# Conformer branch: shifted convolution outputs with LayerNorm sums gathered as the convolution proceeds, statistics moved into the attention loop, and an engine choice for the output-projection weights

A Trainium2 kernel in Tile, reviewed for correctness before it was run.

## The reference

~~~python
import jax, jax.numpy as jnp
from jax import lax
import numpy as np
D_MODEL = 1024
BATCH = 1
SEQ = 512
DEPTH = 1
CONV_DIM = 1024
CONV_KERNEL = 31
CONV_PAD = (CONV_KERNEL - 1) // 2
N_HEADS = 16
N_KV_HEADS = 4
HEAD_DIM = 64
ATTN_DIM = N_HEADS * HEAD_DIM
KV_DIM = N_KV_HEADS * HEAD_DIM
WINDOW = 128
BLOCK = 128
NEG_INF = -1e30
N_BRANCH = 2
IN_DIM = 2 * CONV_DIM + ATTN_DIM + 2 * KV_DIM + N_BRANCH * D_MODEL
PEER_HEADS = 8
PEER_KEY_DIM = 256
PEER_HALF = PEER_KEY_DIM // 2
N_KEYS = 128
N_EXPERTS = N_KEYS * N_KEYS
PEER_TOPK = 16
TOKEN_CHUNK = 128
EPS = 1e-6
kernel_name = "hybrid_conformer_swa_peer_block"
def rmsnorm(x, g):
    xf = x.astype(jnp.float32)
    y = xf * lax.rsqrt(jnp.mean(xf * xf, axis=-1, keepdims=True) + EPS)
    return (y * g.astype(jnp.float32)).astype(x.dtype)
def layernorm(x, g, b):
    xf = x.astype(jnp.float32)
    mu = jnp.mean(xf, axis=-1, keepdims=True)
    var = jnp.mean(jnp.square(xf - mu), axis=-1, keepdims=True)
    y = (xf - mu) * lax.rsqrt(var + EPS)
    return (y * g.astype(jnp.float32) + b.astype(jnp.float32)).astype(x.dtype)
def conformer_conv(a_in, dw_w, dw_b, ln_g, ln_b, w_pw):
    u = a_in[..., :CONV_DIM] * jax.nn.sigmoid(a_in[..., CONV_DIM:])
    u = lax.conv_general_dilated(
        u, dw_w[:, None, :], window_strides=(1,), padding=[(CONV_PAD, CONV_PAD)],
        dimension_numbers=('NWC', 'WIO', 'NWC'), feature_group_count=CONV_DIM) + dw_b
    u = layernorm(u, ln_g, ln_b)
    u = jax.nn.silu(u)
    return u @ w_pw
def windowed_gqa(q, k, v, sink):
    b, s = q.shape[0], q.shape[1]
    nb = s // BLOCK
    grp = N_HEADS // N_KV_HEADS
    span = BLOCK + 2 * WINDOW
    kp = jnp.pad(k, ((0, 0), (WINDOW, WINDOW), (0, 0), (0, 0)))
    vp = jnp.pad(v, ((0, 0), (WINDOW, WINDOW), (0, 0), (0, 0)))
    qb = q.reshape(b, nb, BLOCK, N_KV_HEADS, grp, HEAD_DIM).transpose(1, 0, 2, 3, 4, 5)
    slopes = jnp.exp2(-8.0 * jnp.arange(1, N_HEADS + 1, dtype=jnp.float32) / N_HEADS)
    slopes = slopes.reshape(N_KV_HEADS, grp)
    r = jnp.arange(BLOCK)[:, None]
    c = jnp.arange(span)[None, :]
    dist = jnp.abs(r + WINDOW - c)
    bias = -slopes[:, :, None, None] * dist.astype(jnp.float32)[None, None]
    in_window = dist <= WINDOW
    sink_f = sink.astype(jnp.float32).reshape(N_KV_HEADS, grp)[None, :, :, None]
    scale = HEAD_DIM ** -0.5
    def block_fn(args):
        i, qi = args
        start = i * BLOCK
        ks = lax.dynamic_slice_in_dim(kp, start, span, axis=1)
        vs = lax.dynamic_slice_in_dim(vp, start, span, axis=1)
        key_pos = start - WINDOW + jnp.arange(span)
        valid = in_window & ((key_pos >= 0) & (key_pos < s))[None, :]
        logits = jnp.einsum('bqkgd,bskd->bkgqs', qi, ks).astype(jnp.float32) * scale + bias
        logits = jnp.where(valid, logits, NEG_INF)
        m = jnp.maximum(logits.max(-1), sink_f)
        p = jnp.exp(logits - m[..., None])
        denom = p.sum(-1) + jnp.exp(sink_f - m)
        o = jnp.einsum('bkgqs,bskd->bqkgd', p, vs.astype(jnp.float32))
        o = o / denom.transpose(0, 3, 1, 2)[..., None]
        return o.astype(q.dtype)
    out = lax.map(block_fn, (jnp.arange(nb), qb))
    return out.transpose(1, 0, 2, 3, 4, 5).reshape(b, s, ATTN_DIM)
def peer_ffn(h, w_query, sub_keys, expert_u, expert_v):
    b, s, d = h.shape
    hc_all = h.reshape((b * s) // TOKEN_CHUNK, TOKEN_CHUNK, d)
    def chunk_fn(hc):
        q = (hc @ w_query).reshape(TOKEN_CHUNK, PEER_HEADS, 2, PEER_HALF)
        sc = jnp.einsum('thpd,pnd->thpn', q, sub_keys).astype(jnp.float32)
        vals, idx = lax.top_k(sc, PEER_TOPK)
        cand = vals[:, :, 0, :, None] + vals[:, :, 1, None, :]
        cand_idx = idx[:, :, 0, :, None] * N_KEYS + idx[:, :, 1, None, :]
        cand = cand.reshape(TOKEN_CHUNK, PEER_HEADS, PEER_TOPK * PEER_TOPK)
        cand_idx = cand_idx.reshape(TOKEN_CHUNK, PEER_HEADS, PEER_TOPK * PEER_TOPK)
        top_s, pos = lax.top_k(cand, PEER_TOPK)
        expert_idx = jnp.take_along_axis(cand_idx, pos, axis=-1)
        gate = jax.nn.softmax(top_s, axis=-1)
        u = expert_u[expert_idx]
        act = jax.nn.gelu(jnp.einsum('thkd,td->thk', u, hc).astype(jnp.float32), approximate=False)
        vv = expert_v[expert_idx]
        return jnp.einsum('thk,thkd->td', (gate * act).astype(hc.dtype), vv)
    return lax.map(chunk_fn, hc_all).reshape(b, s, d)
def setup_inputs(seed: int = 0) -> dict:
    key = jax.random.key(seed)
    ks = jax.random.split(key, 18)
    f32 = jnp.float32
    nrm = lambda k, shape, sc: jax.random.normal(k, shape, f32) * sc
    return {
        "x": nrm(ks[0], (BATCH, SEQ, D_MODEL), 1.0),
        "norm1_g": 1.0 + nrm(ks[1], (DEPTH, D_MODEL), 0.02),
        "w_in": nrm(ks[2], (DEPTH, D_MODEL, IN_DIM), D_MODEL ** -0.5),
        "conv_dw_w": nrm(ks[3], (DEPTH, CONV_KERNEL, CONV_DIM), CONV_KERNEL ** -0.5),
        "conv_dw_b": nrm(ks[4], (DEPTH, CONV_DIM), 0.02),
        "conv_ln_g": 1.0 + nrm(ks[5], (DEPTH, CONV_DIM), 0.02),
        "conv_ln_b": nrm(ks[6], (DEPTH, CONV_DIM), 0.02),
        "conv_w_pw": nrm(ks[7], (DEPTH, CONV_DIM, D_MODEL), CONV_DIM ** -0.5),
        "attn_sink": nrm(ks[8], (DEPTH, N_HEADS), 0.5),
        "attn_w_o": nrm(ks[9], (DEPTH, ATTN_DIM, D_MODEL), ATTN_DIM ** -0.5),
        "w_out": nrm(ks[10], (DEPTH, D_MODEL, D_MODEL), D_MODEL ** -0.5),
        "norm2_g": 1.0 + nrm(ks[11], (DEPTH, D_MODEL), 0.02),
        "peer_w_query": nrm(ks[12], (DEPTH, D_MODEL, PEER_HEADS * PEER_KEY_DIM), D_MODEL ** -0.5),
        "peer_sub_keys": nrm(ks[13], (DEPTH, 2, N_KEYS, PEER_HALF), PEER_HALF ** -0.5),
        "peer_u": nrm(ks[14], (DEPTH, N_EXPERTS, D_MODEL), D_MODEL ** -0.5),
        "peer_v": nrm(ks[15], (DEPTH, N_EXPERTS, D_MODEL), 0.25),
        "final_g": 1.0 + nrm(ks[16], (D_MODEL,), 0.02),
    }
def reference(x, norm1_g, w_in, conv_dw_w, conv_dw_b, conv_ln_g, conv_ln_b, conv_w_pw,
              attn_sink, attn_w_o, w_out, norm2_g, peer_w_query, peer_sub_keys,
              peer_u, peer_v, final_g):
    b, s, d = x.shape
    o_conv = 2 * CONV_DIM
    o_q = o_conv + ATTN_DIM
    o_k = o_q + KV_DIM
    o_v = o_k + KV_DIM
    for l in range(DEPTH):
        h = rmsnorm(x, norm1_g[l])
        z = h @ w_in[l]
        conv_in = z[..., :o_conv]
        q = z[..., o_conv:o_q].reshape(b, s, N_HEADS, HEAD_DIM)
        k = z[..., o_q:o_k].reshape(b, s, N_KV_HEADS, HEAD_DIM)
        v = z[..., o_k:o_v].reshape(b, s, N_KV_HEADS, HEAD_DIM)
        gates = jax.nn.sigmoid(z[..., o_v:].astype(jnp.float32)).astype(x.dtype)
        gates = gates.reshape(b, s, N_BRANCH, d)
        conv_out = conformer_conv(conv_in, conv_dw_w[l], conv_dw_b[l], conv_ln_g[l],
                                  conv_ln_b[l], conv_w_pw[l])
        attn_out = windowed_gqa(q, k, v, attn_sink[l]) @ attn_w_o[l]
        merged = gates[:, :, 0, :] * conv_out + gates[:, :, 1, :] * attn_out
        x = x + merged @ w_out[l]
        h2 = rmsnorm(x, norm2_g[l])
        x = x + peer_ffn(h2, peer_w_query[l], peer_sub_keys[l], peer_u[l], peer_v[l])
    return rmsnorm(x, final_g)
_drawn_inputs = setup_inputs
def setup_inputs(seed=0):
    import zlib
    import numpy as np
    out = dict(_drawn_inputs(seed))
    spreads = {}
    factors = {'norm1_g': 3.9,
     'conv_dw_b': 8.907,
     'conv_ln_g': 14.711,
     'conv_ln_b': 14.968,
     'attn_sink': 48.056,
     'norm2_g': 12.48,
     'final_g': 8.227}
    for name, (base, spread) in spreads.items():
        noise = np.random.default_rng([zlib.crc32(name.encode()), seed]).standard_normal(out[name].shape)
        drawn = base * np.exp(spread * noise) if base else spread * noise
        out[name] = __import__('jax').numpy.asarray(drawn.astype(out[name].dtype))
    for name, factor in factors.items():
        out[name] = (out[name] * factor).astype(out[name].dtype)
    return out
~~~

## The kernel before

This version passed the check below.

Parts that the change does not touch are left out, as marked.

~~~python
from contextlib import ExitStack
import concourse.bass as bass
import concourse.tile as tile
from concourse import mybir
from concourse._compat import with_exitstack
F32 = mybir.dt.float32
F32R = mybir.dt.float32r
F16 = mybir.dt.float16
I32 = mybir.dt.int32
U32 = mybir.dt.uint32
AF = mybir.ActivationFunctionType
OP = mybir.AluOpType
AX = mybir.AxisListType
PSUM = bass.MemoryType.PSUM
P = 128
S = 512
D = 1024
NT = S // P
KD = D // P
TAPS = 31
PAD = 15
NH = 16
HP = 8
TOPK = 16
NKEY = 128
EPS = 1e-6
NB = 3
TB = NB * P
GT = 32
GI = 4
LEAD = 36
TB8 = 8
VB, PB, VR, GB = 4, 3, 2, 5
UQ, UB = 2, 4
LAST = 3
FIRST = 2
RAW = 3
R_BOTH = 2.67
R_ONE = 1.13
GSC = 32768.0
@with_exitstack
def encoder_block(ctx, tc, x, xT, g1, w_in, taps, dwb, lng, lnb, w_pw, sink, w_o, w_out, g2, g2row,
                  w_query, keys, ut, u, v, gfin, out):
    nc = tc.nc
    ACT, DVE, POOL, PE, SP = nc.scalar, nc.vector, nc.gpsimd, nc.tensor, nc.sync
    def f(ap):
        return ap.bitcast(F32)
    def bcast(row, n):
        return bass.AP(tensor=row.tensor, offset=row.offset, ap=[[0, P], [1, n]])
    def split(hi, lo, src, lo_engine):
        ACT.activation(hi, src, AF.Copy)
        lo_engine.tensor_tensor(lo, src, f(hi), op=OP.subtract)
    def mm3(ps, ws, ms, first=True, last=True):
        n = len(ws)
        for i, ((wh, wl), (mh, ml)) in enumerate(zip(ws, ms)):
            PE.matmul(ps, wh, mh, start=first and i == 0, stop=False)
            PE.matmul(ps, wh, ml, start=False, stop=False)
            PE.matmul(ps, wl, mh, start=False, stop=last and i == n - 1)
    const = ctx.enter_context(tc.tile_pool(name="const", bufs=1))
    ident = const.tile([P, P], F32, name="ident")
    ones = const.tile([P, P], F32, name="ones")
    DVE.memset(ident, 0.0)
    POOL.iota(ones, pattern=[[1, P]], base=0, channel_multiplier=-1, allow_small_or_imprecise_dtypes=True)
    DVE.tensor_scalar(ident, ones, 0.0, None, op0=OP.is_equal)
    DVE.memset(ones, 1.0 / D)
    epst = const.tile([P, 1], F32, name="epst")
    DVE.memset(epst, EPS)
    warm = const.tile([P, 1], F32, name="warm")
    big = ctx.enter_context(tc.tile_pool(name="big", bufs=2))
    def bigtile():
        return big.tile([P, KD, S], F32R, name="big")
    def rstd_of(src, sm, scratch):
        ss = sm.tile([P, 1], F32, name="ss")
        ACT.activation(scratch, src, AF.Square, accum_out=ss)
        ACT.activation(ss, ss, AF.Sqrt, scale=1.0 / D, bias=epst)
        rs = sm.tile([P, 1], F32, name="rs")
        DVE.reciprocal(rs, ss)
        return rs
    def scale_row(dst, src, rs):
        DVE.tensor_scalar(dst, src, rs, None, op0=OP.mult)
    def spread(xs, gvec, ps, hi, lo, t0):
        n = len(xs)
        cs = slice(t0 * P, (t0 + n) * P)
        for k in range(KD):
            tp = ps.tile([P, S], F32, name="mm")
            tpf = tp[:, :n * P]
            for i, xn in enumerate(xs):
                PE.transpose(tp[:, i * P:(i + 1) * P], xn[:, k * P:(k + 1) * P], ident)
            ACT.activation(hi[:, k, cs], tpf, AF.Copy, scale=gvec[:, k:k + 1])
            DVE.scalar_tensor_tensor(lo[:, k, cs], tpf, gvec[:, k:k + 1], f(hi[:, k, cs]),
                                     op0=OP.mult, op1=OP.subtract)
    def halves(pool, raw, lo_engine):
        ws, n = [], KD // 2
        for q in range(2):
            hi = pool.tile([P, n, P], F32R, name="whi", bufs=4)
            lo = pool.tile([P, n, P], F32R, name="wlo", bufs=4)
            split(hi, lo, raw[:, q * n:(q + 1) * n, :], lo_engine)
            ws += [(hi[:, k, :], lo[:, k, :]) for k in range(n)]
        return ws
    kc = ExitStack()
    WOE = (POOL, DVE)
    with ExitStack() as fc:
        wst = fc.enter_context(tc.tile_pool(name="wst", bufs=2))
        def weights(src, lo_engine=POOL):
            raw = wst.tile([P, KD, P], F32, name="wraw", bufs=3)
            SP.dma_start(raw.rearrange("p k c -> p (k c)"), src)
            return halves(wst, raw, lo_engine)
        psm = fc.enter_context(tc.tile_pool(name="psm", bufs=2, space=PSUM))
        sm = fc.enter_context(tc.tile_pool(name="sm", bufs=4))
        mc = ExitStack()
        gat = mc.enter_context(tc.tile_pool(name="gat", bufs=1))
        sg = [gat.tile([P, KD, S], F32, name=f"sg{i}") for i in range(2)]
        cpool = mc.enter_context(tc.tile_pool(name="cpool", bufs=1))
        cv = cpool.tile([P, KD, S], F32, name="cv")
        vec = {"g1": const.tile([P, KD], F32, name="g1")}
        hT_hi, hT_lo = bigtile(), bigtile()
        hT = [(hT_hi[:, k, :], hT_lo[:, k, :]) for k in range(KD)]
        def proj(src, rhs, ws=None, lo_engine=POOL, ps=None):
            ws = ws or weights(src, lo_engine)
            ps = psm.tile([P, S], F32, name="mm") if ps is None else ps
            mm3(ps, ws, rhs)
            return ps
        qp = mc.enter_context(tc.tile_pool(name="qp", bufs=1))
        qh = qp.tile([P, KD, S], F32R, name="qh")
        ql = qp.tile([P, KD, S], F32R, name="ql")
        with ExitStack() as ac:
            kvp = ac.enter_context(tc.tile_pool(name="kvp", bufs=1))
            kh = kvp.tile([P, 2, S], F32R, name="kh")
            kl = kvp.tile([P, 2, S], F32R, name="kl")
            vh = kvp.tile([P, NT, 2 * P], F32R, name="vh")
            vl = kvp.tile([P, NT, 2 * P], F32R, name="vl")
            dist = kvp.tile([P, 3 * P], F32, name="dist")
            aw = ac.enter_context(tc.tile_pool(name="aw", bufs=2))
            psa = ac.enter_context(tc.tile_pool(name="psa", bufs=2, space=PSUM))
            glup = ExitStack()
            psc = glup.enter_context(tc.tile_pool(name="psc", bufs=2, space=PSUM))
            gl = glup.enter_context(tc.tile_pool(name="gl", bufs=2))
            xh = [(qh[:, k, :], ql[:, k, :]) for k in range(KD)]
            rsB, ssq = sg[0][:, 0, :], sg[0][:, 1, :]
            sqs = [sg[0][:, 2 + n, :] for n in range(2)]
            gv = vec["g1"]
            def whalf(raw, q, ws):
                n = KD // 2
                hi = wst.tile([P, n, P], F32R, name="whi", bufs=4)
                lo = wst.tile([P, n, P], F32R, name="wlo", bufs=4)
                split(hi, lo, raw[:, q * n:(q + 1) * n, :], POOL)
                ws += [(hi[:, m, :], lo[:, m, :]) for m in range(n)]
            def square(k):
                dst = ssq if k == 0 else sqs[k % 2]
                ACT.activation(dst, cv[:, k, :], AF.Square)
                if k:
                    DVE.tensor_tensor(ssq, ssq, dst, op=OP.add)
            ordered = {mybir.EngineType.Activation, mybir.EngineType.DVE, mybir.EngineType.SP,
                       mybir.EngineType.PE}
            with tc.manual_schedule(engines=ordered):
                raws = [wst.tile([P, KD, P], F32, name="wraw", bufs=3) for _ in range(2)]
# ... lines 157 to 160 left out
                def x_load(q, k, n=1):
                    q.dma_start(cv[:, k:k + n, :], xT[k:k + n].rearrange("k p s -> p k s"))
                ACT.dma_start(gv, g1)
                w_load(SP, 0, 0)
# ... lines 165 to 171 left out
                x_load(SP, 6, 2)
                ACT.activation(warm, epst, AF.Sqrt)
                wa, wg = [], []
                pa0, pg0 = (psm.tile([P, S], F32, name="mm") for _ in range(2))
                for k in range(KD):
                    if k % 4 == 0:
                        whalf(raws[0], k // 4, wa)
                    ACT.activation(qh[:, k, :], cv[:, k, :], AF.Copy, scale=gv[:, k:k + 1])
                    DVE.scalar_tensor_tensor(ql[:, k, :], cv[:, k, :], gv[:, k:k + 1], f(qh[:, k, :]),
                                             op0=OP.mult, op1=OP.subtract)
                    if k % 4 == 0:
                        whalf(raws[1], k // 4, wg)
# ... lines 184 to 189 left out
                ms = psc.tile([P, S], F32, name="ca")
                PE.matmul(ms, ones, ssq, start=True, stop=True)
                ACT.activation(rsB, ms, AF.Sqrt, bias=epst)
                ACT.activation(warm, epst, AF.Sigmoid)
                DVE.reciprocal(rsB, rsB)
            for name, src in (("dwb", dwb), ("lng", lng), ("lnb", lnb), ("g2", g2)):
                vec[name] = const.tile([P, KD], F32, name=name)
                POOL.dma_start(vec[name], src)
            tapt = const.tile([P, KD, TAPS], F32, name="tapt")
            POOL.dma_start(tapt, taps)
            sinkt = const.tile([P, NH], F32, name="sinkt")
            POOL.dma_start(sinkt, bcast(sink, NH))
            keyt = const.tile([P, 2, NKEY], F32, name="keyt")
            POOL.dma_start(keyt, keys)
            def glu_mm(i):
                pool, name = ((psa, "s") if i % 2 else (psm, "mm"))
                return [proj(w_in[j], xh if i < RAW else hT, ps=pool.tile([P, S], F32, name=name)) for j in (i, 8 + i)]
            def glu(i, pp=None):
                pa, pg = pp or glu_mm(i)
                sgm = gl.tile([P, S], F32, name="sgm")
                if i < RAW:
                    with tc.high_priority():
                        DVE.tensor_tensor(sgm, pg, rsB, op=OP.mult)
                    ACT.activation(sgm, sgm, AF.Sigmoid)
                    with tc.high_priority():
                        DVE.tensor_tensor(sgm, sgm, rsB, op=OP.mult)
                else:
                    ACT.activation(sgm, pg, AF.Sigmoid)
                ub = gl.tile([P, S + 2 * PAD], F32, name="ub", bufs=4)
                POOL.memset(ub[:, :PAD], 0.0)
                POOL.memset(ub[:, PAD + S:], 0.0)
                with tc.high_priority():
                    DVE.tensor_tensor(ub[:, PAD:PAD + S], pa, sgm, op=OP.mult)
                return ub
            def conv(pair, ubs):
                accs = [psc.tile([P, S], F32, name="ca") for _ in pair]
                for j in range(TAPS):
                    for i, ub, acc in zip(pair, ubs, accs):
                        if j == 0:
                            DVE.tensor_scalar(acc, ub[:, :S], tapt[:, i, 0:1], vec["dwb"][:, i:i + 1],
                                              op0=OP.mult, op1=OP.add)
                        else:
                            DVE.scalar_tensor_tensor(cv[:, i, :] if j == TAPS - 1 else acc, ub[:, j:j + S],
                                                     tapt[:, i, j:j + 1], acc, op0=OP.mult, op1=OP.add)
            ub0 = glu(0, (pa0, pg0))
            for k in range(KD):
                DVE.scalar_tensor_tensor(cv[:, k, :], cv[:, k, :], gv[:, k:k + 1], rsB, op0=OP.mult, op1=OP.mult)
                split(hT_hi[:, k, :], hT_lo[:, k, :], cv[:, k, :], (DVE, POOL)[k % 2])
            ub01 = [ub0, glu(1)]
            conv((0, 1), ub01)
            ub23 = [glu(2), glu(3)]
            for i in range(2):
                ps = proj(w_in[24 + i], hT)
                with tc.high_priority():
                    split(kh[:, i, :], kl[:, i, :], ps, DVE)
            vps = psa.tile([P, 2, 2, P], F32, name="pt", bufs=2)
            vps2 = psa.tile([P, 2, 2, P], F32, name="pt", bufs=2)
            vt = []
            for i in range(2):
                ps = proj(w_in[26 + i], hT)
                a = aw.tile([P, 4, 3 * P], F32, name="L", bufs=3).rearrange("p a b -> p (a b)")[:, :S]
                ACT.activation(a, ps, AF.Copy)
                vt.append(a)
            for t in range(NT):
                for i in range(2):
                    PE.transpose((vps if t < 2 else vps2)[:, t % 2, i, :], vt[i][:, t * P:(t + 1) * P], ident)
            for j, vp in enumerate((vps, vps2)):
                with tc.high_priority():
                    split(vh[:, 2 * j:2 * j + 2, :], vl[:, 2 * j:2 * j + 2, :],
                          vp.rearrange("p a b c -> p a (b c)"), DVE)
            def qproj(i):
                ps = proj(w_in[16 + i], hT)
                with tc.high_priority():
                    split(qh[:, i, :], ql[:, i, :], ps, DVE)
            def gate(i):
                ps = proj(w_in[28 + i], hT)
                ACT.activation(sg[i // KD][:, i % KD, :], ps, AF.Copy)
            biases = {}
            def make_bias(g):
                bt = aw.tile([P, 4, 3 * P], F32, name="bias", bufs=1)
                for i in range(4):
                    slope = 2.0 ** (-8.0 * (4 * g + i + 1) / NH)
                    ACT.activation(bt[:, i, :], dist, AF.Copy, scale=-8.0 * slope)
                biases[g] = bt
            def attend(g, b):
# ... lines 275 to 280 left out
                L = aw.tile([P, 4, 3 * P], F32, name="L", bufs=3)
                m = sm.tile([P, 4], F32, name="m")
                for i in range(4):
                    s_ps = psa.tile([P, S], F32, name="s")
# ... lines 285 to 287 left out
                    DVE.tensor_tensor_reduce(L[:, i, :n], s_ps[:, :n], biases[g][:, i, c0:c0 + n], 0.125,
                                             sinkt[:, h:h + 1], OP.add, OP.max, m[:, i:i + 1])
                nm = sm.tile([P, 4], F32, name="nm")
                DVE.tensor_scalar(nm, m, -1.0, None, op0=OP.mult)
                es = sm.tile([P, 4], F32, name="es")
                DVE.tensor_tensor(es, sinkt[:, 4 * g:4 * g + 4], m, op=OP.subtract)
                den = sm.tile([P, 4], F32, name="den")
                for i in range(4):
                    ACT.activation(L[:, i, :n], L[:, i, :n], AF.Exp, bias=nm[:, i:i + 1],
                                   accum_out=den[:, i:i + 1])
                ACT.activation(es, es, AF.Exp)
                DVE.tensor_tensor(den, den, es, op=OP.add)
                rd = sm.tile([P, 4], F32, name="rd")
                DVE.reciprocal(rd, den)
                for i in range(4):
                    if i % 2:
                        ACT.activation(L[:, i, :n], L[:, i, :n], AF.Copy, scale=rd[:, i:i + 1])
                    else:
                        DVE.tensor_scalar(L[:, i, :n], L[:, i, :n], rd[:, i:i + 1], None, op0=OP.mult)
                o_ps = pso.tile([P, 4, P], F32, name="o")
                for j in range(k1 - k0):
                    pt = psa.tile([P, 4, P], F32, name="pt", bufs=2)
                    for i in range(4):
                        PE.transpose(pt[:, i, :], L[:, i, j * P:(j + 1) * P], ident)
                    ph = aw.tile([P, S], F32R, name="ph")
                    pl = aw.tile([P, S], F32R, name="pl")
# ... lines 314 to 319 left out
            dtmp = aw.tile([P, 4, 3 * P], F32, name="L", bufs=3)[:, 0, :]
            POOL.iota(dist, pattern=[[-1, 3 * P]], base=P, channel_multiplier=1,
                      allow_small_or_imprecise_dtypes=True)
            tc.keep_in_program_order(DVE.scalar_tensor_tensor(dist, dist, -1.0, dist, op0=OP.mult, op1=OP.max))
            DVE.tensor_scalar(dtmp, dist, float(P), 1e32, op0=OP.is_gt, op1=OP.mult)
            DVE.tensor_tensor(dist, dist, dtmp, op=OP.add)
            gates = [gate_of for k in range(KD) for gate_of in (KD + k, k)]
            def fill(n):
# ... lines 328 to 334 left out
                qproj(i)
            fill(3)
            conv((4, 5), ub45)
            ub67 = [glu(6), glu(7)]
            fill(6)
            conv((6, 7), ub67)
            fill(2)
            glup.close()
            pso = ac.enter_context(tc.tile_pool(name="pso", bufs=1, space=PSUM))
            for g in range(4):
                make_bias(g)
                for b in range(NT):
                    attend(g, b)
                    if b == 1 or (g, b) == (0, 3):
                        fill(1)
            lnp = ac.enter_context(tc.tile_pool(name="lnp", bufs=2))
            ac_hi, ac_lo = bigtile(), bigtile()
            mu_ps = pso.tile([P, S], F32, name="ln")
            for k in range(KD):
                PE.matmul(mu_ps, ones, cv[:, k, :], start=k == 0, stop=k == KD - 1)
            mu = lnp.tile([P, S], F32, name="rs", bufs=1)
            ACT.activation(mu, mu_ps, AF.Copy)
            var = pso.tile([P, S], F32, name="ln")
            for k in range(KD):
                DVE.tensor_tensor(cv[:, k, :], cv[:, k, :], mu, op=OP.subtract)
                sq = lnp.tile([P, S], F32, name="sq")
                ACT.activation(sq, cv[:, k, :], AF.Square)
                PE.matmul(var, ones, sq, start=k == 0, stop=k == KD - 1)
            rs = lnp.tile([P, S], F32, name="rs", bufs=1)
            ACT.activation(rs, var, AF.Sqrt, bias=epst)
            DVE.reciprocal(rs, rs)
            for k in range(KD):
                DVE.tensor_tensor(cv[:, k, :], cv[:, k, :], rs, op=OP.mult)
                act = lnp.tile([P, S], F32, name="act", bufs=2)
                ACT.activation(act, cv[:, k, :], AF.Silu, scale=vec["lng"][:, k:k + 1],
                               bias=vec["lnb"][:, k:k + 1])
                split(ac_hi[:, k, :], ac_lo[:, k, :], act, DVE)
            acT = [(ac_hi[:, k, :], ac_lo[:, k, :]) for k in range(KD)]
            oT = [(qh[:, k, :], ql[:, k, :]) for k in range(KD)]
            def sigmoid(i):
                sgf = sg[i].rearrange("p k s -> p (k s)")
                ACT.activation(sgf, sgf, AF.Sigmoid)
            sigmoid(1)
            for j in range(KD):
                ps = proj(w_o[j], oT, lo_engine=DVE)
                DVE.tensor_tensor(sg[1][:, j, :], ps, sg[1][:, j, :], op=OP.mult)
            sigmoid(0)
        keep = kc.enter_context(tc.tile_pool(name="keep", bufs=1, side="right"))
        smx = kc.enter_context(tc.tile_pool(name="smx", bufs=2, side="right"))
        x1 = [keep.tile([P, D], F32, name=f"x1_{t}") for t in range(NT)]
        for t in range(NT):
            SP.dma_start(x1[t], x[t * P:(t + 1) * P, :])
        mg_hi, mg_lo = qh, ql
        wp0 = fc.enter_context(tc.tile_pool(name="wp0", bufs=1, side="right"))
        def out_weights(pool, hf):
            ws = []
            for k in range(KD):
                raw = wp0.tile([P, 512], F32, name="oraw", bufs=4)
                SP.dma_start(raw, w_out[hf, k])
                hi = pool.tile([P, 512], F32R, name=f"ohi{k}")
                lo = pool.tile([P, 512], F32R, name=f"olo{k}")
                split(hi, lo, raw, WOE[hf])
                ws.append((hi, lo))
            return ws
        def out_half(hf, ws):
            cs = slice(hf * 512, (hf + 1) * 512)
            for t in (1, 2, 3, 0):
                ts = slice(t * P, (t + 1) * P)
                ps = psm.tile([P, S], F32, name="mm")
                mm3(ps, [(mg_hi[:, k, ts], mg_lo[:, k, ts]) for k in range(KD)], ws)
                DVE.tensor_tensor(x1[t][:, cs], ps, x1[t][:, cs], op=OP.add)
                if hf == 1:
                    SP.dma_start(xdram[t * P:(t + 1) * P, :], x1[t])
                    if t:
                        scale_row(x1[t], x1[t], rstd_of(x1[t], smx, psq.tile([P, D], F32, name="junk", bufs=1)))
                        if t == NT - 1:
                            spread(x1[1:], vec["g2"], psq, h2_hi, h2_lo, 1)
        for j in range(KD):
            ps = proj(w_pw[j], acT, lo_engine=DVE)
            a = sg[0][:, j, :]
            DVE.tensor_tensor(a, ps, a, op=OP.mult)
            DVE.tensor_tensor(a, a, sg[1][:, j, :], op=OP.add)
            split(mg_hi[:, j, :], mg_lo[:, j, :], a, DVE)
        w0 = out_weights(wp0, 0)
        out_half(0, w0)
        qc = ExitStack()
        psq = qc.enter_context(tc.tile_pool(name="psq", bufs=2, space=PSUM, side="right"))
        xdram = nc.dram_tensor("x1_dram", [S, D], F32, kind="Internal").ap()
        h2_hi, h2_lo = bigtile(), bigtile()
        mc.close()
        wp1 = fc.enter_context(tc.tile_pool(name="wp1", bufs=1))
        out_half(1, out_weights(wp1, 1))
    psh = ctx.enter_context(tc.tile_pool(name="psh", bufs=2, space=PSUM))
    ust = ctx.enter_context(tc.tile_pool(name="ust", bufs=2))
    hring = ctx.enter_context(tc.tile_pool(name="hring", bufs=LEAD + 2))
    res = ctx.enter_context(tc.tile_pool(name="res", bufs=1))
    gate_w = res.tile([P, NKEY], F32, name="gate_w")
    eidx = res.tile([P, NKEY], I32, name="eidx")
    hdram = nc.dram_tensor("h2_dram", [P, D], F32, kind="Internal").ap()
    sdram = nc.dram_tensor("sc_dram", [P, HP, 2, NKEY], F32, kind="Internal").ap()
    gdram = [nc.dram_tensor(f"gates{t}_dram", [NKEY // GI, P, P // GT, GI, GT], F32, kind="Internal").ap()
             for t in range(NB)]
    hblk = {}
    def u_block(i):
        raw = ust.tile([P, KD, P], F32, name="uraw", bufs=2)
        SP.dma_start(raw.rearrange("p k c -> p (k c)"), ut[i])
        ps = psh.tile([P, TB], F32, name="hps")
        for q in range(UQ):
            n = KD // UQ
            ks = slice(q * n, (q + 1) * n)
            hi = ust.tile([P, n, P], F32R, name="uhi", bufs=UB)
            lo = ust.tile([P, n, P], F32R, name="ulo", bufs=UB)
            split(hi, lo, raw[:, ks, :], POOL)
            mm3(ps, [(hi[:, k, :], lo[:, k, :]) for k in range(n)],
                [(h2_hi[:, q * n + k, P:], h2_lo[:, q * n + k, P:]) for k in range(n)], q == 0, q == UQ - 1)
        hb = hring.tile([P, TB], F32, name="hb")
# ... lines 451 to 453 left out
    with ExitStack() as rc:
        rw = rc.enter_context(tc.tile_pool(name="rw", bufs=1))
        sm = rc.enter_context(tc.tile_pool(name="sm2", bufs=4))
        iotar = rw.tile([P, NKEY], F16, name="iotar")
        POOL.iota(iotar, pattern=[[1, NKEY]], base=0, channel_multiplier=0, allow_small_or_imprecise_dtypes=True)
        iota8 = iotar.rearrange("p (a b) -> p a b", b=2)[:, None].to_broadcast([P, 2 * TB8, NKEY // 2, 2])
        def top16(vout, iout, src):
# ... lines 461 to 463 left out
            rep = sel.tile([P, P], F32, name="rep", bufs=2)
# ... lines 465 to 467 left out
        def topk(t, h, srcs):
            for p in range(2):
                top16(vals[t][:, h, p, :], idxs[t][:, h, p, :], srcs[p])
            cand = sel.tile([P, 112], F32, name="cand", bufs=2)
            for a0, a1, n, o in ((0, 4, TOPK, 0), (4, TOPK, 4, 64)):
                shape = [P, a1 - a0, n]
                POOL.tensor_tensor(cand[:, o:o + (a1 - a0) * n].rearrange("p (a b) -> p a b", b=n),
                                   vals[t][:, h, 0, a0:a1, None].to_broadcast(shape),
                                   vals[t][:, h, 1, None, :n].to_broadcast(shape), op=OP.add)
            top16(topv[t][:, h, :], topi[t][:, h, :], cand)
        nlead = [0]
# ... lines 479 to 483 left out
        HH = HP // 2
        def select(t, q):
            hs = slice(q * HH, (q + 1) * HH)
            nk = HH * TOPK
            bits = sel.tile([P, 5, nk], U32, name="bits")
            tif = topi[t][:, hs, :].rearrange("p h k -> p (h k)")
            for n, (val, op) in enumerate(((4, OP.logical_shift_right), (15, OP.bitwise_and),
                                           (2, OP.logical_shift_right), (3, OP.bitwise_and),
                                           (6, OP.logical_shift_right))):
                DVE.tensor_scalar(bits[:, n, :], tif, val, None, op0=op)
            fa = sel.tile([P, 2, nk], F16, name="fa", bufs=2)
            DVE.scalar_tensor_tensor(fa[:, 0, :], bits[:, 2, :], -12.0, bits[:, 0, :], op0=OP.add, op1=OP.subtract)
            DVE.tensor_tensor(fa[:, 1, :], bits[:, 3, :], bits[:, 1, :], op=OP.subtract)
            DVE.tensor_tensor(fa, fa, bits[:, 4, None, :].to_broadcast([P, 2, nk]), op=OP.mult)
            fd = sel.tile([P, 2, nk, 2], F16, name="fd", bufs=2)
            DVE.tensor_tensor(fd, fa[:, :, :, None].to_broadcast([P, 2, nk, 2]),
                              bits[:, 0:2, :, None].to_broadcast([P, 2, nk, 2]), op=OP.add)
            ixf = sel.tile([P, 2, HH, TOPK], F16, name="ixf", bufs=2)
            DVE.tensor_copy(ixf, idxs[t][:, hs].rearrange("p h s k -> p s h k"))
            oh = sel.tile([P, 2, HH, TOPK, TOPK], F16, name="oh", bufs=2)
# ... lines 504 to 508 left out
            DVE.tensor_tensor(oh3, oh3, ixf.rearrange("p s h a -> p (s h) a")[:, :, None, :]
                              .to_broadcast([P, 2 * HH, TOPK, TOPK]), op=OP.mult)
            DVE.tensor_reduce(ij[t][:, 0:2, hs, :].rearrange("p s h k -> p s (h k)"),
                              oh.rearrange("p s h k a -> p s (h k) a"), AX.X, OP.add)
            ge = ij[t][:, 2, hs, :]
            tv = topv[t][:, hs, :]
            DVE.tensor_tensor(ge, tv, tv[:, :, 0:1].to_broadcast([P, HH, TOPK]), op=OP.subtract)
            ACT.activation(ge, ge, AF.Exp)
            gs = sel.tile([P, HH], F32, name="gs", bufs=2)
            DVE.tensor_reduce(gs, ge, AX.X, OP.add)
            DVE.reciprocal(gs, gs)
            DVE.tensor_tensor(ge, ge, gs[:, :, None].to_broadcast([P, HH, TOPK]), op=OP.mult)
        with qc:
            with tc.tile_pool(name="n2", bufs=1, side="right") as n2:
                g2t = n2.tile([P, D], F32, name="g2t")
                SP.dma_start(g2t, bcast(g2row, D))
                xn = n2.tile([P, D], F32, name="xn")
                scale_row(xn, x1[0], rstd_of(x1[0], smx, psq.tile([P, D], F32, name="junk", bufs=1)))
                spread([xn], vec["g2"], psq, h2_hi, h2_lo, 0)
                DVE.tensor_tensor(xn, xn, g2t, op=OP.mult)
                SP.dma_start(hdram, xn)
            kc.close()
            sel = selc.enter_context(tc.tile_pool(name="sel", bufs=1, side="right"))
            iota16 = sel.tile([P, TOPK], F16, name="iota16")
            POOL.iota(iota16, pattern=[[1, TOPK]], base=0, channel_multiplier=0, allow_small_or_imprecise_dtypes=True)
            own = [(sel if t == 0 else rw) for t in range(NT)]
            vals = [own[t].tile([P, HP, 2, TOPK], F32, name=f"vals{t}") for t in range(NT)]
            idxs = [own[t].tile([P, HP, 2, TOPK], U32, name=f"idxs{t}") for t in range(NT)]
            ij = [own[t].tile([P, 3, HP, TOPK], F32, name=f"ij{t}") for t in range(NT)]
            topv = [own[t].tile([P, HP, TOPK], F32, name=f"topv{t}") for t in range(NT)]
            topi = [own[t].tile([P, HP, TOPK], U32, name=f"topi{t}") for t in range(NT)]
            wst = qc.enter_context(tc.tile_pool(name="wst2", bufs=2))
            qw = qc.enter_context(tc.tile_pool(name="qw", bufs=2))
            pss = qc.enter_context(tc.tile_pool(name="pss", bufs=2, space=PSUM))
            h2T = [(h2_hi[:, k, :], h2_lo[:, k, :]) for k in range(KD)]
            def qproj2(n):
                raw = wst.tile([P, KD, P], F32, name="wraw", bufs=3)
                SP.dma_start(raw.rearrange("p k c -> p (k c)"), w_query[n])
                ws = halves(wst, raw, POOL)
                ps = psq.tile([P, S], F32, name="mm")
                mm3(ps, ws, h2T)
                qt = qw.tile([P, S], F32, name="qt")
                ACT.activation(qt, ps, AF.Copy)
                return qt
            def score(n, qt):
                h, p = divmod(n, 2)
                sp = pss.tile([P, NT, P], F32, name="sc")
                for t in range(NT):
                    PE.matmul(sp[:, t, :], qt[:, t * P:(t + 1) * P], keyt[:, p, :], start=True, stop=True)
                sc = qw.tile([P, NT, P], F32, name="sct", bufs=4)
                ACT.activation(sc, sp, AF.Copy)
                SP.dma_start(sdram[:, h, p], sc[:, 0, :])
                return sc
            qts = {0: qproj2(0)}
            for h in range(HP):
                scs = []
                for p in range(2):
                    n = 2 * h + p
                    if n + 1 < 2 * HP:
                        qts[n + 1] = qproj2(n + 1)
                    scs.append(score(n, qts.pop(n)))
                if h == HP - 1:
                    lead(2)
# ... lines 572 to 575 left out
        gw = rc.enter_context(tc.tile_pool(name="gw", bufs=1))
        stp = rc.enter_context(tc.tile_pool(name="stp", bufs=2))
        psg = rc.enter_context(tc.tile_pool(name="psg", bufs=2, space=PSUM))
        def build(t):
            tp = psg.tile([P, 4, P], F32, name="gp", bufs=4)
            for s in range(3):
                PE.transpose(tp[:, s, :], ij[t][:, s].rearrange("p h k -> p (h k)"), ident)
            def twice(s):
                a = tp[:, s, :].rearrange("p (g t) -> p g t", t=TB8)
                return a[..., None].to_broadcast([P, P // TB8, TB8, 2])
            tt = gw.tile([P, P // TB8, 4, TB8, 2], F16, name="tt", bufs=2)
            for s in range(3):
                ACT.activation(tt[:, :, s], twice(s), AF.Copy, scale=1.0 if s < 2 else GSC)
            DVE.scalar_tensor_tensor(tt[:, :, 3], twice(2), GSC, tt[:, :, 2], op0=OP.mult, op1=OP.subtract)
            tq = psg.tile([P, 512], F32, name="tq", bufs=2)
            ACT.activation(tq, tt.rearrange("p g s t b -> p (g s t b)").bitcast(F32), AF.Copy)
            tqv = tq.bitcast(F16).rearrange("p (g s t b) -> p g s t b", s=4, t=TB8, b=2)
            for c in range(P // GT):
                st = stp.tile([P, NKEY, GT], F32, name="st")
                for q8 in range(GT // TB8):
                    lead(0)
                    n = c * GT + q8 * TB8
                    oij, ohl = (gw.tile([P, 2, TB8, NKEY], F16, name=nm, bufs=2) for nm in ("oij", "ohl"))
# ... lines 599 to 605 left out
                    DVE.tensor_tensor(ohl.rearrange("p s t (a b) -> p s t a b", b=2),
                                      jj[:, None].to_broadcast([P, 2, TB8, NKEY // 2, 2]),
                                      rows(2).rearrange("p (s t) a b -> p s t a b", s=2), op=OP.mult)
                    for q4 in range(TB8 // 4):
                        gp = psg.tile([P, 4, NKEY], F32, name="gp", bufs=4)
                        for k in range(4):
                            m = q4 * 4 + k
                            PE.matmul(gp[:, k, :], ohl[:, 0, m, :], oij[:, 0, m, :], start=True, stop=False)
                            PE.matmul(gp[:, k, :], ohl[:, 1, m, :], oij[:, 0, m, :], start=False, stop=True)
                        o = q8 * TB8 + q4 * 4
                        ACT.activation(st[:, :, o:o + 4], gp.rearrange("p t i -> p i t"), AF.Copy, scale=1.0 / GSC)
                SP.dma_start(gdram[t - 1][:, :, c].rearrange("g j i t -> j g i t"),
                             st.rearrange("p (g i) t -> p g i t", i=GI))
# ... lines 619 to 622 left out
    pacc = ctx.enter_context(tc.tile_pool(name="pacc", bufs=1, space=PSUM))
    accs = [[pacc.tile([P, 512], F32, name=f"acc{t}_{h}") for h in range(2)] for t in range(NB)]
    vst = ctx.enter_context(tc.tile_pool(name="vst", bufs=2))
    dots = res.tile([P, NKEY], F32, name="dots")
    def gather(table, c):
        row = gath.tile([P, D], F32, name="row")
# ... lines 629 to 648 left out
    def v_prep(i):
        if i >= NKEY:
            return
        if i % GI == 0:
            gt = vst.tile([P, TB // GT, GI, GT], F32, name="gt")
# ... lines 654 to 657 left out
        ph = vst.tile([P, TB], F32R, name="ph", bufs=PB)
        pl = vst.tile([P, TB], F32R, name="pl", bufs=PB)
        raw = vst.tile([P, D], F32, name="vraw", bufs=VR)
        SP.dma_start(raw, v[i * P:(i + 1) * P, :])
        hl = vst.tile([P, 2, D], F32R, name="vhl", bufs=VB)
# ... lines 663 to 685 left out
    def finish(t, accum):
        xo = gath.tile([P, D], F32, name="row")
        SP.dma_start(xo, xdram[t * P:(t + 1) * P, :])
        y = ust.tile([P, KD, P], F32, name="uraw", bufs=2).rearrange("p k c -> p (k c)") if t < NB else xo
        ss = res.tile([P, 2], F32, name="ssf", bufs=2)
# ... lines 691 to 695 left out
        rs = res.tile([P, 1], F32, name="rsf", bufs=2)
# ... lines 697 to 703 left out
    def first_topk(h):
        sc0 = sel.tile([P, 2, NKEY], F32, name="sc0", bufs=2)
# ... lines 706 to 709 left out
    NP = len(pre)
# ... lines 711 to 722 left out
    h2tok = vst.tile([P, D], F32, name="h2tok", bufs=1)
    yacc = vst.tile([P, D], F32, name="yacc", bufs=1)
# ... lines 725 to 729 left out
    gath = ctx.enter_context(tc.tile_pool(name="gath", bufs=GB, side="right"))
# ... lines 731 to 743 left out
    gfint = vst.tile([P, D], F32, name="h2tok", bufs=1)
# ... lines 745 to 796 left out
def kernel(**inputs):
# ... lines 798 to 802 left out
    for name, a in _layout(np, inputs).items():
        arrays[f"in_{name}_dram"] = a
        args.append(nc.dram_tensor(f"in_{name}_dram", a.shape, mybir.dt.from_np(a.dtype), kind="ExternalInput").ap())
    args.append(nc.dram_tensor("out_0_dram", (S, D), F32, kind="ExternalOutput").ap())
# ... lines 807 to 811 left out
~~~

## The change

The LayerNorm after the depthwise convolution used to need two full passes of reductions over `cv` once attention had ended. The new code shifts every convolution output by the mean of the first 256 channels, which LayerNorm ignores, so that variance can be taken safely as the mean of squares minus the squared mean. GpSimd gathers the sum and the sum of squares for blocks 0 to 5 while VectorE runs the next taps, and `ln_sums` finishes both with a few matmuls after the first attention block. The idle gate slices of `sg` serve as scratch, and the low halves of the `w_o` weights move from VectorE to GpSimd.

~~~diff
--- before.py
+++ after.py
@@ -220,18 +220,43 @@
                 POOL.memset(ub[:, PAD + S:], 0.0)
                 with tc.high_priority():
                     DVE.tensor_tensor(ub[:, PAD:PAD + S], pa, sgm, op=OP.mult)
                 return ub
+            cshift, ssum = sg[0][:, 6, :], sg[0][:, 7, :]
+            sqt, sqsum = sg[1][:, 6, :], sg[1][:, 7, :]
             def conv(pair, ubs):
                 accs = [psc.tile([P, S], F32, name="ca") for _ in pair]
+                offs = []
+                for i in pair:
+                    if i > 1:
+                        offs.append(accs[1] if i % 2 else sg[0][:, 5, :])
+                        ACT.activation(offs[-1], cshift, AF.Identity, scale=-1.0, bias=vec["dwb"][:, i:i + 1])
                 for j in range(TAPS):
-                    for i, ub, acc in zip(pair, ubs, accs):
-                        if j == 0:
+                    for n, (i, ub, acc) in enumerate(zip(pair, ubs, accs)):
+                        if j == 0 and i < 2:
                             DVE.tensor_scalar(acc, ub[:, :S], tapt[:, i, 0:1], vec["dwb"][:, i:i + 1],
                                               op0=OP.mult, op1=OP.add)
                         else:
                             DVE.scalar_tensor_tensor(cv[:, i, :] if j == TAPS - 1 else acc, ub[:, j:j + S],
-                                                     tapt[:, i, j:j + 1], acc, op0=OP.mult, op1=OP.add)
+                                                     tapt[:, i, j:j + 1], acc if j else offs[n],
+                                                     op0=OP.mult, op1=OP.add)
+                if pair[0] == 0:
+                    ps = psm.tile([P, S], F32, name="mm")
+                    for i in pair:
+                        PE.matmul(ps, ones, cv[:, i, :], start=i == 0, stop=i == 1)
+                    ACT.activation(cshift, ps, AF.Copy, scale=float(KD // 2))
+                    for i in pair:
+                        POOL.tensor_tensor(cv[:, i, :], cv[:, i, :], cshift, op=OP.subtract)
+                if pair[0] < KD - 2:
+                    for i in pair:
+                        if i == 1:
+                            POOL.tensor_tensor(ssum, cv[:, 0, :], cv[:, 1, :], op=OP.add)
+                        elif i:
+                            POOL.tensor_tensor(ssum, ssum, cv[:, i, :], op=OP.add)
+                        sq = sqt if i else sqsum
+                        POOL.tensor_tensor(sq, cv[:, i, :], cv[:, i, :], op=OP.mult)
+                        if i:
+                            POOL.tensor_tensor(sqsum, sqsum, sq, op=OP.add)
             ub0 = glu(0, (pa0, pg0))
             for k in range(KD):
                 DVE.scalar_tensor_tensor(cv[:, k, :], cv[:, k, :], gv[:, k:k + 1], rsB, op0=OP.mult, op1=OP.mult)
                 split(hT_hi[:, k, :], hT_lo[:, k, :], cv[:, k, :], (DVE, POOL)[k % 2])
@@ -340,31 +365,37 @@
             conv((6, 7), ub67)
             fill(2)
             glup.close()
             pso = ac.enter_context(tc.tile_pool(name="pso", bufs=1, space=PSUM))
+            lnp = ac.enter_context(tc.tile_pool(name="lnp", bufs=2))
+            mu = lnp.tile([P, S], F32, name="mu", bufs=1)
+            rs = lnp.tile([P, S], F32, name="rs", bufs=1)
+            def ln_sums():
+                ps = pso.tile([P, S], F32, name="ln")
+                for n, a in enumerate((ssum, cv[:, KD - 2, :], cv[:, KD - 1, :])):
+                    PE.matmul(ps, ones, a, start=n == 0, stop=n == 2)
+                ACT.activation(mu, ps, AF.Copy)
+                ACT.activation(rs, mu, AF.Square)
+                ps = pso.tile([P, S], F32, name="ln")
+                for n in range(2):
+                    sq = lnp.tile([P, S], F32, name="act", bufs=2)
+                    ACT.activation(sq, cv[:, KD - 2 + n, :], AF.Square)
+                    PE.matmul(ps, ones, sq, start=n == 0, stop=False)
+                PE.matmul(ps, ones, sqsum, start=False, stop=True)
+                DVE.tensor_tensor(rs, ps, rs, op=OP.subtract)
             for g in range(4):
                 make_bias(g)
                 for b in range(NT):
                     attend(g, b)
+                    if (g, b) == (0, 0):
+                        ln_sums()
                     if b == 1 or (g, b) == (0, 3):
                         fill(1)
-            lnp = ac.enter_context(tc.tile_pool(name="lnp", bufs=2))
             ac_hi, ac_lo = bigtile(), bigtile()
-            mu_ps = pso.tile([P, S], F32, name="ln")
-            for k in range(KD):
-                PE.matmul(mu_ps, ones, cv[:, k, :], start=k == 0, stop=k == KD - 1)
-            mu = lnp.tile([P, S], F32, name="rs", bufs=1)
-            ACT.activation(mu, mu_ps, AF.Copy)
-            var = pso.tile([P, S], F32, name="ln")
+            ACT.activation(rs, rs, AF.Sqrt, bias=epst)
+            DVE.reciprocal(rs, rs)
             for k in range(KD):
                 DVE.tensor_tensor(cv[:, k, :], cv[:, k, :], mu, op=OP.subtract)
-                sq = lnp.tile([P, S], F32, name="sq")
-                ACT.activation(sq, cv[:, k, :], AF.Square)
-                PE.matmul(var, ones, sq, start=k == 0, stop=k == KD - 1)
-            rs = lnp.tile([P, S], F32, name="rs", bufs=1)
-            ACT.activation(rs, var, AF.Sqrt, bias=epst)
-            DVE.reciprocal(rs, rs)
-            for k in range(KD):
                 DVE.tensor_tensor(cv[:, k, :], cv[:, k, :], rs, op=OP.mult)
                 act = lnp.tile([P, S], F32, name="act", bufs=2)
                 ACT.activation(act, cv[:, k, :], AF.Silu, scale=vec["lng"][:, k:k + 1],
                                bias=vec["lnb"][:, k:k + 1])
@@ -375,9 +406,9 @@
                 sgf = sg[i].rearrange("p k s -> p (k s)")
                 ACT.activation(sgf, sgf, AF.Sigmoid)
             sigmoid(1)
             for j in range(KD):
-                ps = proj(w_o[j], oT, lo_engine=DVE)
+                ps = proj(w_o[j], oT)
                 DVE.tensor_tensor(sg[1][:, j, :], ps, sg[1][:, j, :], op=OP.mult)
             sigmoid(0)
         keep = kc.enter_context(tc.tile_pool(name="keep", bufs=1, side="right"))
         smx = kc.enter_context(tc.tile_pool(name="smx", bufs=2, side="right"))
~~~

## The check

The check is the build for the chip, then a run in the instruction-level simulator with its race detector on. The run must end, and the outputs must be finite and agree with the reference within bounds. The ways it can end:

A. it passes
B. a data race: two accesses to the same memory (SBUF, PSUM or DRAM) that nothing orders, a PSUM bank conflict among them
C. a semaphore race: a wait that different increments can meet, or an increment or clear that is not ordered with a wait and can change what the wait sees
D. deadlock or hang: instructions wait on each other for ever, whether the build finds the cycle, the simulator stops, or the run times out
E. NaN or inf turns up in an output or on the way
F. wrong values: finite, but they differ from the reference by more than the check allows
G. a read of memory that was never written or still holds another tile's data, or an access out of bounds
H. the build refuses the kernel: no space, an operand or instruction that the hardware rules do not allow, or a check of the builder such as low-precision accumulation
I. the chip stops the program with an error

## The review, before the run

**Scratch inside `sg`: the place that deserves the least trust.** The new buffers are `sg[0]` slices 5, 6, 7 and `sg[1]` slices 6, 7, all of which `gate(i)` later overwrites.
- The gate list runs 8, 0, 9, 1, 10, 2, 11, 3, 12, 4, 13, 5, 14, 6, 15, 7.
- The visible calls `fill(3)`, `fill(6)` and `fill(2)` take eleven, ending at 13. The body of `fill` is not shown; taking from the front is assumed.
- Left over are 5, 14, 6, 15, 7, which are `sg[0][5]`, `sg[1][6]`, `sg[0][6]`, `sg[1][7]`, `sg[0][7]`: exactly the five borrowed slices.
- They are filled at (0,1), (0,3), (1,1), (2,1) and (3,1). `ln_sums()` runs at (0,0), so its reads of `ssum` and `sqsum` come first in program order, and Tile orders the later writes behind them.
- The fills total 3+6+2+5 = 16, so every slice holds its gate before `sigmoid(1)` and `sigmoid(0)`.
- `rsB`, `ssq` and `sqs` occupy `sg[0]` slices 0 to 3 and do not overlap.

**Shift arithmetic.** `ones` holds 1/1024. Two blocks give sum/1024, and `scale=float(KD // 2)` makes it sum/256, the mean of 256 channels. Blocks 0 and 1 are shifted by the GpSimd subtract. Blocks 2 to 7 start from `-cshift + dwb`. All eight carry the same per-token shift, so `cv - mu` is the centred value.

**Sums.** `ssum` is cv0+cv1, then blocks 2 to 5 are added. `sqsum` starts at block 0 and adds 1 to 5 through `sqt`. `ln_sums` adds blocks 6 and 7 to each. Nothing is counted twice or missed, and no slice is read before it is written.

**Numerics.** After the shift the mean is about one sixteenth of a standard deviation, so `ps - rs` loses almost nothing in fp32. A negative variance is not plausible. The rounding differs from the old form by about 1e-7, which should not disturb expert selection beyond what already passed.

**Convolution accumulators.** For odd `i > 1` ScalarE writes `accs[1]`, so it takes its "ca" slot before `accs[0]`. Both slots belong to the previous pair, whose reads all precede these writes in program order, so no slot cycle arises. At j = 0 the even block reads `sg[0][5]` and `ub` from SBUF, both starting at partition 0. The odd block reads one PSUM operand and updates it in place, as later taps already do. For pair 0, `offs` is empty but never indexed, because j = 0 takes the `tensor_scalar` branch.

**PSUM slots and banks.** The extra "mm" tile in `conv((0, 1))` follows `pa0` and `pg0`, both consumed by `glu(0)`; `glu(1)` uses "s". It may delay `glu(2)`, but it cannot block it for ever. Banks are 2 mm + 2 s + 2 pt + 2 ca = 8, then "o" and "ln" replace "ca". The two "ln" tiles share one slot, and the first is read into `mu` before the second begins.

**Accumulation flags.** The shift group starts at i = 0 and stops at i = 1. The square group starts at n = 0 and stops at `sqsum`. Each group owns its bank.

**SBUF.** `lnp` opens earlier but at the same stack position. It needs 2+2+4 = 8 KiB per partition, against 10 KiB before. It reuses the space of `gl`, whose readers end with `conv((6, 7))`, and Tile waits for their release. `mu` and `rs` now have separate slots, so both can live through attention.

**Engine rules.** All new GpSimd operands (`cv`, `cshift`, `ssum`, `sqt`, `sqsum`, raw weights) are in SBUF, in line with the Trainium skill's "PSUM — Partial Sum Buffer", which bars GpSimd from PSUM. ScalarE's write to `accs[1]` is fp32, which that page allows. `AF.Identity` with a per-partition bias has the same form as the existing `AF.Silu` call.

**Program order and closures.** Every new dependency points forward in program order, so `tc.keep_in_program_order` adds no cycle. The `mu` and `rs` that `ln_sums` closes over are not rebound before its call.

Chances: A 90%, B 1%, C 0.5%, D 2.5%, E 0.5%, F 3%, G 1%, H 1%, I 0.5%.

Forecast: A

## The result

The version passed the check. It also gave the right result on a Trainium2 chip.

## An earlier try

An earlier version of this change was refused by the build:

~~~text
ValueError: Not enough space for pool "gl" with 16.5 kb per partition, max_allocated=0 in MemoryType.SB. There was 14.46875 kb per partition left
  Pool allocated at kernel.py:137
  line 839, in kernel: encoder_block(tc, *args)
~~~

From that version to this one:

~~~diff
--- before.py
+++ after.py
@@ -222,19 +222,19 @@
                     DVE.tensor_tensor(ub[:, PAD:PAD + S], pa, sgm, op=OP.mult)
                 return ub
             cshift, ssum = sg[0][:, 6, :], sg[0][:, 7, :]
             sqt, sqsum = sg[1][:, 6, :], sg[1][:, 7, :]
             def conv(pair, ubs):
                 accs = [psc.tile([P, S], F32, name="ca") for _ in pair]
                 offs = []
                 for i in pair:
                     if i > 1:
-                        offs.append(gl.tile([P, S], F32, name="off", bufs=2))
+                        offs.append(accs[1] if i % 2 else sg[0][:, 5, :])
                         ACT.activation(offs[-1], cshift, AF.Identity, scale=-1.0, bias=vec["dwb"][:, i:i + 1])
                 for j in range(TAPS):
                     for n, (i, ub, acc) in enumerate(zip(pair, ubs, accs)):
                         if j == 0 and i < 2:
                             DVE.tensor_scalar(acc, ub[:, :S], tapt[:, i, 0:1], vec["dwb"][:, i:i + 1],
                                               op0=OP.mult, op1=OP.add)
                         else:
                             DVE.scalar_tensor_tensor(cv[:, i, :] if j == TAPS - 1 else acc, ub[:, j:j + S],
                                                      tapt[:, i, j:j + 1], acc if j else offs[n],
~~~

## Which parts matter

Each of these was run through the same check:

- the change without its part at lines 233 to 233 (from `tapt[:, i, j:j + 1], acc, op0=OP.mult, op1=OP.add)`) of the kernel before: read memory that it had not written, or went out of bounds ("RuntimeError: Attempt to read data for sbuf tensor sg0_82 (id: 10) accessed memory that's uninitialized")
- the change without its part at lines 348 to 366 (from `if b == 1 or (g, b) == (0, 3):`) of the kernel before: passed the check

## Why

The change passes because its scratch is free when borrowed, every channel carries the same shift, and each sum is complete before it is read.

**Where the scratch lives.** The earlier try put the start offsets in `gl` with `name="off", bufs=2` and was refused: `gl` needed 16.5 kb and 14.46875 kb were left. The two `off` buffers are 4 kb of that. `gl` without them is 12.5 kb and fits; even one would make 14.5 kb, over by 0.03125 kb. The passing version therefore uses `accs[1]` for the odd block and `sg[0][:, 5, :]` for the even one.

**When the scratch is given back.** The gate list runs 8, 0, 9, 1, 10, 2, 11, 3, 12, 4, 13, 5, 14, 6, 15, 7. The visible `fill(3)`, `fill(6)` and `fill(2)` take eleven, so 5, 14, 6, 15 and 7 remain. These are exactly the borrowed slices. The attention loop fills them after (0,1), (0,3), (1,1), (2,1) and (3,1), which brings the total to sixteen. `ln_sums()` stands after `attend` at (0,0), ahead of all five.

Tile orders accesses as the code is written, so a misplaced reuse here would give wrong values rather than a race. Nine gates are filled before `conv((6, 7), ub67)`; three more there (4, 13 and 5) would put gate 5 into `sg[0][:, 5, :]`, and the next offset would overwrite it. Calling `ln_sums` after the fill at (2,1) would read gate 15 in place of `sqsum`. Neither was run.

**One shift for all channels.** Blocks 0 and 1 lose `cshift` through `POOL.tensor_tensor(..., op=OP.subtract)`. Blocks 2 to 7 start from `scale=-1.0, bias=vec["dwb"]` applied to `cshift`. LayerNorm drops a common shift. The run without the part at lines 348 to 366 shows this: it keeps the shift and the GpSimd sums but restores the old two-pass statistics, and it passed. That part moves the statistics; correctness does not require it. Had blocks 0 and 1 missed the subtraction, the channels would differ by the shift and the values would be wrong (not run).

**Sums complete and written first.** In `conv`, the additions follow the subtraction, so `ssum` and `sqsum` see shifted data. Blocks 0 to 5 go in there, and `ln_sums` adds `KD - 2` and `KD - 1`. The run without the part at line 233 removes the `offs[n]` operand and, in the same hunk, the code that writes `cshift`, `ssum` and `sqsum`. It read unwritten memory in `sg0_82`. `cshift` and `ssum` both lie in `sg[0]`. The first such reader in code order is the `AF.Identity` activation for block 2, though the message names no slice.

**PSUM.** `accs[1]` now takes its "ca" slot before `accs[0]`, because ScalarE writes it ahead of the taps. Both slots come from the previous pair, whose taps stand earlier in the code, so no wait points backwards. The two "ln" tiles share one slot; the first is copied into `mu` before the second is written.

**Not settled.** No run uses the mean of squares without the shift, so the need for it on these inputs is open. The body of `fill` is left out above; the count of sixteen and the pass support taking gates from the front. No run isolates the move of the `w_o` low halves to GpSimd, and no time is shown.

## On a chip

The right result on the chip settles the values for that run, but not whether the version is faster. The Trainium skill's "SBUF — State Buffer" says a VectorE instruction with two SBUF inputs contends with a GpSimd instruction that reads SBUF. The first tap of blocks 2, 4 and 6 now has two such inputs beside the new GpSimd sums, so the gain in time has to be measured.

## The review in hindsight

The forecast was right. The deciding step was the slice-by-slice match, "exactly the five borrowed slices", followed by placing each fill against `ln_sums()` at (0,0) and adding the fills up to 16. It marked the unseen body of `fill` as assumed.

The claim that all eight blocks "carry the same per-token shift" is backed by the run that restored the two-pass statistics and passed. "No slice is read before it is written" is the property that the other partial run broke.

The SBUF paragraph looked only at `lnp`. It did not ask why the even offset sits in a gate slice; the earlier refusal shows that `gl` had no room for even one more 2 kb tile. This did not affect the forecast, because the passing version adds nothing to `gl`.

## What to carry to other kernels

When a change borrows slices of a buffer that is filled later, list the order of the later fills and check that the last scratch read or write of each slice comes before that slice's fill; ordering by the framework does not protect against a reuse written in the wrong place. Check that every borrowed slice is written before its first reader; where nothing has written the slice earlier, a missing producer shows up as an uninitialised read. Before adding a tile to a pool, compute the pool's size against the space left: here a single extra 2 kb buffer would have been too much. When a shift is introduced because a later step ignores it, check that every element receives the same shift.
